# A change to a kernel

A Trainium2 kernel in raw Bass. Each change is traced through the code before it is run; then its result is given, and at the end why.

## The inputs

From the reference program:

~~~python
D_MODEL = 1024
BATCH = 1
SEQ = 1024
DEPTH = 1
DEC_BATCH = 1
DEC_SEQ = 32
PAST_LEN = 512
CHUNK = 64
D_PLE = 256
D_MIX = D_MODEL
D_A = D_MIX // 4
H_A = 4
GMLP_CHUNK = 128
D_B = D_MIX // 4
CONV_W = 3
D_C = D_MIX // 2
H_C = 4
DV_C = D_C // H_C
DK_C = DV_C // 2
GATE_RANK = 16
GATE_TAU = 16.0
D_FF = 2816
EPS = 1e-6
SPLIT_SIZES = (D_A, D_A, D_B, D_B, D_B, H_C * DK_C, H_C * DK_C, D_C, D_C, GATE_RANK)
P_TOT = sum(SPLIT_SIZES)
SPLIT_IDX = tuple(int(s) for s in np.cumsum(SPLIT_SIZES)[:-1])
kernel_name = "hybrid_streaming_gmlp_conv_gla_step"
_drawn_inputs = setup_inputs
def setup_inputs(seed: int = 0) -> dict:
    key = jax.random.key(seed)
    ks = jax.random.split(key, 32)
    def nrm(k, shape, scale=1.0):
        return jax.random.normal(k, shape, jnp.float32) * scale
    def gain(k, shape):
        return 1.0 + 0.05 * jax.random.normal(k, shape, jnp.float32)
    return {
        "x_prompt": nrm(ks[0], (BATCH, SEQ, D_MODEL)),
        "x_sample": nrm(ks[1], (DEC_BATCH, DEC_SEQ, D_MODEL)),
        "p_prompt": nrm(ks[2], (DEPTH, BATCH, SEQ, D_PLE)),
        "p_sample": nrm(ks[3], (DEPTH, DEC_BATCH, DEC_SEQ, D_PLE)),
        "state_conv": nrm(ks[4], (DEPTH, DEC_BATCH, CONV_W - 1, D_B)),
        "state_gla": nrm(ks[5], (DEPTH, DEC_BATCH, H_C, DK_C, DV_C), 0.5),
        "norm_ffn1": gain(ks[6], (DEPTH, D_MODEL)),
        "w_ffn1_gate": nrm(ks[7], (DEPTH, D_MODEL, D_FF), D_MODEL ** -0.5),
        "w_ffn1_up": nrm(ks[8], (DEPTH, D_MODEL, D_FF), D_MODEL ** -0.5),
        "w_ffn1_down": nrm(ks[9], (DEPTH, D_FF, D_MODEL), D_FF ** -0.5),
        "norm_mix": gain(ks[10], (DEPTH, D_MODEL)),
        "w_in": nrm(ks[11], (DEPTH, D_MODEL, P_TOT), D_MODEL ** -0.5),
        "w_s": nrm(ks[12], (DEPTH, H_A, GMLP_CHUNK, GMLP_CHUNK), GMLP_CHUNK ** -0.5),
        "b_s": 1.0 + 0.01 * jax.random.normal(ks[13], (DEPTH, H_A, GMLP_CHUNK), jnp.float32),
        "conv_w": nrm(ks[14], (DEPTH, CONV_W, D_B), CONV_W ** -0.5),
        "w_gate2": nrm(ks[15], (DEPTH, GATE_RANK, H_C * DK_C), GATE_RANK ** -0.5),
        "b_gate2": nrm(ks[16], (DEPTH, H_C * DK_C), 0.1),
        "gla_norm": gain(ks[17], (DEPTH, D_C)),
        "w_o": nrm(ks[18], (DEPTH, D_MIX, D_MODEL), D_MIX ** -0.5),
        "norm_ffn2": gain(ks[19], (DEPTH, D_MODEL)),
        "w_ffn2_gate": nrm(ks[20], (DEPTH, D_MODEL, D_FF), D_MODEL ** -0.5),
        "w_ffn2_up": nrm(ks[21], (DEPTH, D_MODEL, D_FF), D_MODEL ** -0.5),
        "w_ffn2_down": nrm(ks[22], (DEPTH, D_FF, D_MODEL), D_FF ** -0.5),
        "norm_ple": gain(ks[23], (DEPTH, D_MODEL)),
        "w_ple_gate": nrm(ks[24], (DEPTH, D_MODEL, D_MODEL), D_MODEL ** -0.5),
        "w_ple_proj": nrm(ks[25], (DEPTH, D_PLE, D_MODEL), D_PLE ** -0.5),
        "final_norm": gain(ks[26], (D_MODEL,)),
    }
def setup_inputs(seed=0):
    import zlib
    import numpy as np
    out = dict(_drawn_inputs(seed))
    spreads = {}
    factors = {'b_s': 8.0, 'gla_norm': 3.966, 'norm_ffn2': 3.879, 'norm_ple': 8.0}
    for name, (base, spread) in spreads.items():
        noise = np.random.default_rng([zlib.crc32(name.encode()), seed]).standard_normal(out[name].shape)
        drawn = base * np.exp(spread * noise) if base else spread * noise
        out[name] = __import__('jax').numpy.asarray(drawn.astype(out[name].dtype))
    for name, factor in factors.items():
        out[name] = (out[name] * factor).astype(out[name].dtype)
    return out
~~~

## The kernel

This version passes the check below. Parts that the changes do not touch are left out, as marked.

~~~python
from contextlib import ExitStack
import concourse.bass as bass
from concourse import mybir
P = 128
F32 = mybir.dt.float32
F32R = mybir.dt.float32r
ALU = mybir.AluOpType
ACT = mybir.ActivationFunctionType
def hybrid_trunk(nc, a, o):
    (y_prompt, y_sample, conv_prompt, gla_prompt, conv_sample, gla_sample, v_sample) = o
    depth, batch, seq, d_ple = a["p_prompt"].shape
    _, dec_batch, dec, d = a["x_sample"].shape[0:1] + a["x_sample"].shape[0:1] + a["x_sample"].shape[1:]
    assert depth == 1 and batch == 1 and dec_batch == 1
    ff = a["w_ffn1_gate"].shape[2]
    T = seq + dec
    KT = d // P
    FT = ff // P
    NB = 3
    TB = T // NB
    assert TB * NB == T and TB <= 512 and FT % 2 == 0
    NTILE = seq // P
    heads, dk, dv = a["state_gla"].shape[2:]
    L = 64
    NPAIR = heads // 2
# ... lines 25 to 30 left out
    COL_U, COL_VA, COL_B, COL_C, COL_X, COL_Q, COL_K, COL_V, COL_R = 0, 2, 4, 6, 8, 10, 12, 14, 18
# ... lines 32 to 36 left out
    HT, TQ = T // 2, T // 4
# ... lines 38 to 66 left out
    u_big = [take_unit(g) for g in g_big]
    g_r = g_big[NTILE:] + [take((SET_B, SET_A)[i % 2]) for i in range(3)]
    u_r = u_big[NTILE:] + [take_unit(g) for g in g_r[1:]]
    g_wo = [take((SET_A, SET_B)[j % 2]) for j in range(KT)]
# ... lines 71 to 77 stand in the diff
    def xg_before(norm):
        return {1: 0, 3: KT}[norm]
    NROUND = 3
    N_STATE_OUT = 9
    N_MIX_IN = GL_ROWS // rank + heads + 2
# ... lines 83 to 108 left out
    for n, (idx, only) in enumerate(order):
# ... lines 110 to 126 left out
    with ctx:
        base = (nc.sbuf_base + 63) // 64 * 64
        top = [base]
        def at(name, shape, dt=F32, offset=None):
            n = 4
            for s in shape[1:]:
                n *= s
            if offset is None:
                offset = top[0]
                top[0] += (n + 31) // 32 * 32
            return nc.alloc_sbuf_tensor_at(name, shape, dt, offset=offset)
# ... lines 138 to 144 stand in the diff
        ricol = at("ricol", [P, NTILE + 1])
        r = at("r", [P, T])
        x_at = top[0]
        x = at("x", [P, KT, T])
        late = x
        SLOT = 2 * KP * HT * 4
        OPS = top[0]
        STAGE = OPS + NPROD * SLOT
        RING = STAGE + 4 * KT * P * 4
        SPARE = RING + NPROD * 2 * KP * P * 4
        assert SPARE + 2 * KT * P * 4 + 1152 <= nc.sbuf_usable_end, (SPARE, nc.sbuf_usable_end)
# ... lines 156 to 161 left out
        WOP = 2 * KP * P * 4
# ... lines 163 to 169 left out
        wh = [at(f"wh{b}", [P, KT, P], F32R, STAGE + (2 + b) * KT * P * 4) for b in range(2)]
        wl = [at(f"wl{b}", [P, KT, P], F32R, SPARE + 1152 + b * KT * P * 4) for b in range(2)]
# ... lines 172 to 192 left out
        bias = at("bias", [P, NPAIR, P])
# ... lines 194 to 207 left out
        sq2 = at("sq2", [P, T], F32, RING + 6 * WOP)
        sq3 = [at(f"sq3{b}", [P, T], F32, OPS + (2 + b) * SLOT + HOLE) for b in range(2)]
        assert RING + 6 * WOP + T * 4 <= SPARE + P
        xh3 = at("xh3", [P, KT, T], F32R, OPS + 4 * SLOT)
        xl3 = [at("xl3a", [P, KP, T], F32R, OPS + 6 * SLOT), at("xl3b", [P, KP, T], F32R, OPS)]
        sg = at("sg", [P, T], F32, OPS + SLOT)
        top[0] = OPS + SLOT + HOLE + T * 4
        hp_hi = at("hp_hi", [P, 2, T], F32R)
        h32 = at("h32", [P, T])
        top[0] += T * 4
        hp_lo = at("hp_lo", [P, 2, T], F32R)
        wpl = at("wpl", [P, 2, d], F32R)
        tg = at("tg", [P, T])
        assert h32.manual_sbuf_range[1] <= OPS + 2 * SLOT + HOLE and top[0] <= OPS + 4 * SLOT
# ... lines 222 to 230 stand in the diff
        ws_in = st_q
        flat = mix[:].rearrange("p a b -> p (a b)")
        ZW = T + 4
        zp = flat[:, 0:2 * ZW].rearrange("p (c t) -> p c t", c=2)
        cacc = flat[:, 2 * ZW:3 * ZW - 2]
        or_tile = [at(f"or_tile{b}", [P, T], F32, RING + b * T * 4)[:, 0:seq] for b in range(2)]
        r_gate = at("r_gate", [P, T], offset=RING + 2 * T * 4)
        or_samples = at("or_samples", [P, heads, dec], F32, RING + 3 * T * 4)
        assert or_samples.manual_sbuf_range[1] <= a_t.manual_sbuf_range[1] and 3 * ZW <= 4 * T
        ps = ctx.enter_context(nc.psum_tensor("ps", [P, 8, 512], F32))
# ... lines 241 to 244 left out
        def sem(name):
            return ctx.enter_context(nc.semaphore(name))
# ... lines 247 to 357 left out
        p_lo = sem("p_lo")
        wp_hi = sem("wp_hi")
        wp_lo = sem("wp_lo")
# ... lines 361 to 378 stand in the diff
        def banks(s):
            return ps[:, SETS[s]:SETS[s] + NB, 0:TB]
        def bank_of(u, idx):
# ... lines 382 to 391 left out
        def x_block(k, t, m=None):
            cs = slice((t - 1) * HT, t * HT)
            if m is None:
# ... lines 395 to 441 left out
        def xh_of(norm, j):
            return (xh if norm == 1 else xh3)[:, j, :]
        def xl_of(norm, j):
            return xl[:, j, :] if norm == 1 else xl3[j // KP][:, j % KP, :]
        def sq_of(norm, j):
            return {1: sq1[j % 2], 2: sq2, 3: sq3[j % 2]}[norm]
        def y_out(t):
            return wpst[:, t % 2, :] if t % 4 < 2 else wst[t % 2][:].rearrange("p a b -> p (a b)")
# ... lines 450 to 452 left out
        X_BANKS = (2, 4, 0, 2, 4, 6, 2, 6, 2)
# ... lines 454 to 460 left out
        def rows_of(t):
            return slice(t * P, min(t * P + P, T))
        def rank_parts(b, m):
            return wh[b][:, :, 0:GL_ROWS].rearrange("p k (c m r) -> p k c m r", c=3, m=2)[:, :, :, m, :]
        def rank_columns(b):
            return wst[b][:, :, 0:rank].unsqueeze(2).broadcast_to([P, KT, 3, rank])
        def wait_copied(eng, n):
            by_act = sum(t < n for t in BY_ACT)
            if n > by_act:
                eng.wait_ge(xt_dve, n - by_act)
# ... lines 471 to 493 stand in the diff
            s, count = used_up(n)
            eng.wait_ge(full[s], count)
        def wait_w_pair(eng, u, n=2, i=0):
            if u == 0:
                eng.wait_ge(w0_landed[n - 1], 16)
            else:
                eng.wait_ge(wp_landed[u % 2], 16 * ((u + 1) // 2) + 16 * i)
        @block.sync
        def _(sp):
            def load(n, src, dst=None):
# ... lines 504 to 510 left out
                sp.dma_start(staged(n)[:] if dst is None else dst, src).then_inc(w_landed[b], 16)
            def column_tile(w, cs):
                return w[0, :, cs].rearrange("(k p) n -> p k n", p=P)
            def load_up(u, w, cs, i=0):
                if not (isinstance(i, int) and u + 2 * i < 2):
                    sp.wait_ge(wop_lo, nth(NPROD, u - 1, 0, i))
                sp.dma_start(wpair[u % 2][:], column_tile(w, cs)).then_inc(wp_landed[u % 2], 16)
# ... lines 518 to 536 left out
            def ffn(f, wg, wu, wd):
# ... lines 538 to 540 left out
                with sp.Fori(0, PAIRS - 1) as i:
                    cs = bass.ds(i * 2 * P + 2 * P, 2 * P)
# ... lines 543 to 557 left out
                        load_h(f, w // NQ, 0, 3)
                    load_down(u + UP_UNITS + w, wd)
                    if change:
                        load_h(f, w // NQ, 3, NPROD)
# ... lines 562 to 568 stand in the diff
            def load_x(t):
                src = a["x_prompt"][0, t * P:t * P + P, :] if t < NTILE else a["x_sample"][0]
                sp.dma_start(x_tokens(t), src).then_inc(x_in[t], 16)
            def load_first(n):
                cs = slice((n - 1) * P, n * P)
                sp.dma_start(wpair[0][:, :, cs], column_tile(ffn_w1[0], cs)).then_inc(w0_landed[n - 1], 16)
# ... lines 575 to 582 left out
            load_up(1, ffn_w1[1], slice(0, 2 * P))
# ... lines 584 to 590 left out
            tiles = [COL_VA, COL_VA + 1, COL_Q, COL_Q + 1, COL_K, COL_K + 1, COL_V, COL_V + 1,
                     COL_V + 2, COL_V + 3] + [COL_B + i for i in range(6)] + [COL_U, COL_U + 1] + \
                    [COL_R + i for i in range(heads)]
            for i, c in enumerate(tiles):
                load(u_va[0] + i, column_tile(a["w_in"], slice(c * P, c * P + P)))
                if i == 1:
# ... lines 597 to 603 left out
                    for h in range(heads):
                        sp.dma_start(bias[64 * (h % 2):64 * (h % 2) + 64, h // 2, :],
                                     a["b_s"][0, h:h + 1, :].broadcast_to([64, P])).then_inc(mix_in, 16)
# ... lines 607 to 625 left out
            for j in range(KT):
                if j == 4:
                    sp.wait_ge(state_out, 16 * N_STATE_OUT)
                    sp.wait_ge(or_full, heads + 1)
# ... lines 630 to 635 left out
                if j == 5:
                    load_up(UNITS, ffn_w2[0], slice(0, 2 * P))
            sp.wait_ge(full[g_wo[-1][0]], g_wo[-1][1] + 1)
            load_up(UNITS + 1, ffn_w2[1], slice(0, 2 * P))
# ... lines 640 to 643 left out
            for j in range(KT):
                load(u_ple[j], column_tile(a["w_ple_gate"], slice(j * P, j * P + P)))
                if j == 1:
                    sp.wait_ge(prod, made(2 * UNITS - 1, 2))
                    sp.dma_start(pnat[:, 0:NTILE, :], a["p_prompt"][0, 0].rearrange("(t p) c -> p t c", p=P)
                                 ).then_inc(p_in, 16)
                    sp.dma_start(pnat[0:dec, NTILE, :], a["p_sample"][0, 0]).then_inc(p_in, 16)
# ... lines 651 to 662 stand in the diff
                    sp.dma_start(y_sample[0], y_out(t)[P - dec:P]).then_inc(outs[t % 4], 16)
            for b in range(4):
                sp.wait_ge(outs[b], 16 * len(range(b, NTILE + 1, 4)))
            sp.wait_ge(state_out, 16 * N_STATE_OUT)
        @block.gpsimd
        def _(pool):
            def add_square(norm, j):
# ... lines 670 to 672 left out
                pool.tensor_tensor(sum_of[norm][:], sum_of[norm][:], sq_of(norm, j)[:], ALU.add
                                   ).then_inc(sq_added, 1)
            def w_sums(u, i=0):
                npair = pairs_of(u)
                m = slice(0, npair)
# ... lines 678 to 704 left out
            pool.memset(ones[:], 1.0).then_inc(ones_set, 1)
            pool.memset(eps[:], EPS).then_inc(ones_set, 1)
            pool.memset(ident[:], 0.0).then_inc(ones_set, 1)
# ... lines 708 to 788 left out
            for j in range(KT - 1):
                pool.wait_ge(ple_set, j + 1)
                pool.tensor_tensor(x[:, j, :], x[:, j, :], h32[:], ALU.add).then_inc(x_added, 1)
        @block.scalar
        def _(act):
            def split_hi(n, width=P):
# ... lines 795 to 801 left out
                if width == rank:
                    act.activation(rank_parts(b, 0), rank_columns(b), ACT.Copy).then_inc(w_hi, 1)
                else:
                    act.activation(wh[b][:], staged(n)[:], ACT.Copy).then_inc(w_hi, 1)
            def x_square(t):
# ... lines 807 to 810 left out
                act.activation(x_scratch[0:w], x_tokens(t), ACT.Square, accum_out=ss[0:w, t:t + 1]).then_inc(x_sq, 1)
# ... lines 812 to 815 left out
            def x_hi(norm, j):
                act.activation(xh_of(norm, j), x[:, j, :], ACT.Copy, scale=gain(norm, j)).then_inc(xg_hi, 1)
            def square(norm, j):
# ... lines 819 to 823 left out
                act.activation((sum_of[norm] if j == 0 else sq_of(norm, j))[:], x[:, j, :], ACT.Square,
                               scale=float(d) ** -0.5).then_inc(sq_set, 1)
            def first_norm_roots():
                act.wait_ge(x_sq, NTILE + 1)
                act.activation(rcol[:, 0:NTILE], ss[:, 0:NTILE], ACT.Sqrt, bias=eps[:], scale=1.0 / d)
                act.activation(rcol[0:dec, NTILE:NTILE + 1], ss[0:dec, NTILE:NTILE + 1], ACT.Sqrt,
                               bias=eps[0:dec], scale=1.0 / d).then_inc(rms_set, 1)
# ... lines 831 to 835 left out
            def norm_log(norm):
                act.wait_ge(r_full, norm + 1)
                act.activation(r[:, seq:T], r_sample_of(norm), ACT.Ln, bias=eps[:])
                act.activation(r[:, 0:seq].rearrange("p (b n) -> p b n", b=2),
                               ps[:, r_banks(norm):r_banks(norm) + 2, :], ACT.Ln, bias=eps[:]).then_inc(log_set, 1)
            def norm_scale(norm):
                act.wait_ge(log_set, norm)
                act.activation(r[:], r[:], ACT.Exp, scale=-0.5).then_inc(r_set, 1)
            def w_op_hi(u, idx, i=0):
                npair = pairs_of(u)
                if idx in (0, 1, 6):
                    n, k = {0: (1, 1), 1: (1, 2), 6: (2, 2)}[idx]
                    wait_w_pair(act, u, n, i)
                    src = w_block(u, n, k, npair)
                else:
                    act.wait_ge(s_sum, nth(4, u, {3: 1, 2: 2, 4: 3, 5: 4}[idx], i))
                    src = wr_raw[idx][:, 0:npair]
                if u % UNITS > 0:
                    act.wait_ge(prod, made(u - 1, idx, i))
                act.activation(wr_hi[idx][:, 0:npair], src, ACT.Copy).then_inc(wop_hi, 1)
            def x_part_hi(f, idx, m):
                k, t = {0: (1, 1), 1: (2, 1), 5: (2, 2), 7: (1, 2)}[idx]
                act.activation(x_op_hi(f, idx)[:, m, :], x_block(k, t, m), ACT.Copy,
                               scale=gain(2 * f, 2 * m + k - 1)).then_inc(xop_hi, 1)
            def y12(f, m, idx):
                act.activation(x_op_raw(f, idx)[:, m, :], x_block(1, 2, m), ACT.Copy,
                               scale=gain(2 * f, 2 * m)).then_inc(y12_set, 1)
            def t1_hi(f, m, n):
                act.wait_ge(t1_raw, n)
                act.activation(x_op_hi(f, 3)[:, m, :], x_op_raw(f, 3)[:, m, :], ACT.Copy,
                               scale=gain(2 * f, 2 * m)).then_inc(xop_hi, 1)
# ... lines 867 to 870 left out
            def t3_late_hi(m):
                act.wait_ge(t3_raw, t3_at(1, m, True))
                act.activation(x_op_hi(1, 4)[:, m, :], x_op_raw(1, 4)[:, m, :], ACT.Copy).then_inc(xop_hi, 1)
            def p_hi_round(g):
                w = min(4 * P, T - 4 * P * g)
                act.wait_ge(p_full, g + 1)
                act.activation(hp_hi[:, :, 4 * P * g:4 * P * g + w], p_ps(g)[:, :, 0:w], ACT.Copy).then_inc(p_hi, 1)
# ... lines 878 to 1056 left out
            act.activation(x_op_hi(0, 4)[:], x_op_raw(0, 4)[:], ACT.Copy).then_inc(xop_hi, 1)
# ... lines 1058 to 1083 left out
            act.activation(w2_parts, w2[0:GL_ROWS, :], ACT.Copy).then_inc(w2_set, 1)
            act.wait_ge(free[g_gl[0]], released[g_gl[0]][g_gl[1]])
            act.activation(gl_parts, gl, ACT.Copy).then_inc(gl_set, 1)
            split_hi(u_qkv[0])
            for c in range(NPAIR):
                s, use = g_z[c]
                act.wait_ge(full[s], use + 1)
                act.activation(mix[:, KE + c, :].rearrange("p (b n) -> p b n", b=NB), banks(s), ACT.Abs,
                               bias=cols[:, row_of["b_gate2"] + c:row_of["b_gate2"] + c + 1]
                               ).then_inc(z_abs, 1)
                act.wait_ge(z_abs, c + 1)
                act.activation(mix[:, KE + c, :], mix[:, KE + c, :], ACT.Exp, scale=-1.0).then_inc(z_exp, 1)
# ... lines 1096 to 1110 left out
            def mixers(p, e, w=P):
# ... lines 1112 to 1126 left out
                act.activation(wh[n % 2][:], wst[n % 2][:], ACT.Copy).then_inc(w_hi, 1)
# ... lines 1128 to 1130 left out
                act.activation(v_n[0:w, :], ps[0:w, 3, :], ACT.Copy).then_inc(v_n_set, 1)
                act.wait_ge(ln_mean, t + 1)
                act.activation(ln[0:w, 8:9], ln[0:w, 7:8], ACT.Sqrt, bias=eps[0:w]).then_inc(ln_root, 1)
# ... lines 1134 to 1147 left out
            def o_log(n):
                act.wait_ge(or_full, n + 1)
                if n == 0:
                    act.activation(or_samples[:].rearrange("p h n -> p (h n)"), ps[:, 6, 0:heads * dec], ACT.Ln,
                                   bias=eps[:]).then_inc(o_log_set, 1)
# ... lines 1153 to 1155 left out
                act.activation(or_tile[n % 2].rearrange("p (b n) -> p b n", b=2), ps[:, 6:8, :], ACT.Ln,
                               bias=eps[:]).then_inc(o_log_set, 1)
            def o_scale(n):
                act.wait_ge(o_log_set, n + 1)
                t_ = or_samples[:].rearrange("p h n -> p (h n)") if n == 0 else or_tile[n % 2]
                act.activation(t_, t_, ACT.Exp, scale=-0.5).then_inc(o_scaled, 1)
# ... lines 1162 to 1172 left out
            def y_part(k):
# ... lines 1174 to 1185 left out
                act.activation(xh[:, k, :], y_of(k), ACT.Copy).then_inc(y_hi, 1)
# ... lines 1187 to 1215 left out
            for j in range(KT):
                if 0 < j < KT - 1:
                    split_hi(u_wo[j + 1])
                if j == KT - 3:
                    act.wait_ge(state_out, 16 * N_STATE_OUT)
                    act.wait_ge(or_full, heads + 1)
# ... lines 1222 to 1258 left out
            first_sum(UNITS, 3, sr[:, 2, :])
            act.wait_ge(sq_added, (KT - 1) * 2)
            w_op_hi(UNITS, 6)
# ... lines 1262 to 1267 stand in the diff
                    p_hi_round(1)
                    act.wait_ge(p_in, 48)
                    act.activation(wph[:, :, 0:P], wpst[:, :, 0:P], ACT.Copy).then_inc(wp_hi, 1)
# ... lines 1271 to 1275 left out
                if j == 0:
                    act.activation(wph[:, :, P:d], wpst[:, :, P:d], ACT.Copy).then_inc(wp_hi, 1)
                if j < KT - 1:
                    act.wait_ge(free[SET_A], released[SET_A][g_gate[j][1]])
# ... lines 1280 to 1315 stand in the diff
                b = n % 2
                dve.wait_ge(w_hi, n + 1)
                if width == rank:
                    dve.tensor_tensor(rank_parts(b, 1), rank_columns(b), rank_parts(b, 0).bitcast(F32),
                                      ALU.subtract).then_inc(w_lo, 1)
                else:
                    dve.tensor_tensor(wl[b][:], staged(n)[:], wh[b][:].bitcast(F32), ALU.subtract
                                      ).then_inc(w_lo, 1)
            def x_lo(norm, j):
                dve.wait_ge(xg_hi, xg_before(norm) + j + 1)
                dve.scalar_tensor_tensor(xl_of(norm, j), x[:, j, :], gain(norm, j),
                                         xh_of(norm, j).bitcast(F32), ALU.mult, ALU.subtract
# ... lines 1328 to 1343 left out
            def w_op_lo(u, idx, i=0):
# ... lines 1345 to 1347 left out
                if idx in (0, 1, 6):
                    n, k = {0: (1, 1), 1: (1, 2), 6: (2, 2)}[idx]
                    src = w_block(u, n, k, npair)
                else:
                    if idx in (2, 3):
                        dve.wait_ge(s_sum, nth(4, u, 4 if idx == 2 else 2, i))
                    src = wr_raw[idx][:, m]
# ... lines 1355 to 1432 left out
            def second_sum(u, v, idx, first, i=0):
                dve.wait_ge(prod, made(u, idx, i))
                dve.wait_ge(act_rd, nth(3, v, {1: 1, 5: 2, 4: 3}[idx], i))
                dve.tensor_tensor(two(first), product_of(u, idx), two(first), ALU.add).then_inc(dve_rd, 1)
# ... lines 1437 to 1507 left out
            def h_sums(k, i=0):
# ... lines 1509 to 1511 left out
                dve.tensor_tensor(hq[:, 2, :], hq[:, 4, :], hq[:, 0, :], ALU.add).then_inc(t_set, 1)
# ... lines 1513 to 1779 left out
            def keep(use, slot):
                src = result(use)
# ... lines 1782 to 1812 left out
            for c in range(NPAIR):
# ... lines 1814 to 1819 left out
                dve.tensor_tensor_scan(mix[:, KE + c, :], reset[:], mix[:, K_ + c, :], 0.0,
                                       ALU.mult, ALU.add).then_inc(g_cum, 1)
            split_lo(u_qkv[2])
            for c in range(NPAIR):
                dve.wait_ge(e_r, 2 * c + 1)
                src = result(g_qkv[c])
# ... lines 1826 to 1829 left out
            for c in range(NPAIR):
                dve.wait_ge(e_r, 2 * c + 2)
                s, use = g_qkv[2 + c]
                src = result(g_qkv[2 + c])
# ... lines 1834 to 1849 left out
            def mixers(p, e, w=P):
# ... lines 1851 to 1868 left out
                for m in range(nblk):
                    rs = slice(L * m, min(L * m + L, w))
# ... lines 1871 to 1874 left out
                dve.reciprocal(ln[0:w, 9:10], ln[0:w, 8:9]).then_inc(ln_inv, 1)
# ... lines 1876 to 1902 left out
                dve.tensor_tensor(mix[:, VA:VA + 2, bass.ds(t * P, w)],
                                  ps[:, 3, 0:2 * P].rearrange("p (c n) -> p c n", c=2)[:, :, 0:w],
                                  bias[:, :, 0:w], ALU.add).then_inc(gm_set, 1)
# ... lines 1906 to 1921 left out
            def scale_r(h):
                src = result(g_r[h])
# ... lines 1924 to 1941 left out
            def conv(c):
                dve.wait_ge(conv_begun, c + 1)
                for m in range(1, 3):
# ... lines 1945 to 1947 left out
                    dve.scalar_tensor_tensor(cacc, zp[:, c, m:m + ZW - 2], cols[:, tap:tap + 1], cacc,
                                             ALU.mult, ALU.add).then_inc(conv_acc, 1)
# ... lines 1950 to 1972 left out
            dve.wait_ge(r_silu, heads)
# ... lines 1974 to 1977 left out
            for j in range(KT):
# ... lines 1979 to 1997 left out
                src = result(g_wo[j])
# ... lines 1999 to 2030 left out
            def p_lo_round(g):
                w = min(4 * P, T - 4 * P * g)
                cs = slice(4 * P * g, 4 * P * g + w)
                dve.wait_ge(p_hi, g + 1)
                dve.tensor_tensor(hp_lo[:, :, cs], p_ps(g)[:, :, 0:w], hp_hi[:, :, cs].bitcast(F32), ALU.subtract
                                  ).then_inc(p_lo, 1)
            def wp_part_lo(n, cs):
# ... lines 2038 to 2043 stand in the diff
                    p_lo_round(1)
                    p_lo_round(2)
                    wp_part_lo(0, slice(0, P))
# ... lines 2047 to 2052 left out
                src = result(g_gate[j])
                if j > 0:
                    dve.wait_ge(gate_sig, j)
                dve.tensor_tensor(blocks(tg[:]), src, blocks(r[:]), ALU.mult).then_inc(free[SET_A], 1)
                if j == 0:
                    wp_part_lo(1, slice(P, d))
                src = result(g_proj[j])
                dve.wait_ge(gate_sig, j + 1)
# ... lines 2061 to 2108 stand in the diff
                if use > 0:
                    pe.wait_ge(free[s], released[s][use - 1])
                else:
                    pe.wait_ge(dve_rd, drained(UNITS - 1, 6))
            def three_passes(out, w_hi_, w_lo_, x_hi_, x_lo_, blks, start, stop):
                for w_, x_ in ((w_hi_, x_hi_), (w_hi_, x_lo_), (w_lo_, x_hi_)):
                    for blk in blks:
                        last = pe.matmul(out(blk), w_, x_[:, blk * TB:blk * TB + TB],
                                         start=start and w_ is w_hi_ and x_ is x_hi_,
                                         stop=stop and w_ is w_lo_)
                return last
            def project(n, s, ready=None, hooks={}, norm=1, tell_used=False):
                pe.wait_ge(w_lo, n + 1)
                b = n % 2
                for k in range(KT):
                    if ready is not None:
# ... lines 2125 to 2278 left out
            def x_tile(t):
# ... lines 2280 to 2282 left out
                earlier = [u for u in range(t) if X_BANKS[u] == X_BANKS[t]]
                if earlier:
                    wait_copied(pe, earlier[-1] + 1)
                w = P if t < NTILE else dec
                src = x_tokens(t)
# ... lines 2288 to 2290 left out
            def rows_as_columns(n):
# ... lines 2292 to 2294 left out
                pe.transpose(ps[:, 7 if n == KT else 3, 0:n], rows[0:n, :], ident[0:n, 0:n]).then_inc(rows_t, 1)
# ... lines 2296 to 2448 left out
            def p_round(g):
# ... lines 2450 to 2453 left out
                else:
                    pe.wait_ge(p_lo, 1)
# ... lines 2456 to 2461 left out
            def ple_proj(j, blks, bank):
                for c in range(2):
                    last = three_passes(lambda blk: ps[:, bank(blk), 0:TB],
                                        wph[:, c, j * P:j * P + P], wpl[:, c, j * P:j * P + P],
                                        hp_hi[:, c, :], hp_lo[:, c, :], blks, c == 0, c == 1)
                return last
            for j in range(KT - 1):
# ... lines 2469 to 2471 left out
                project(u_ple[j], SET_A, (xg_lo, xg_before(3)) if j == 0 else None,
                        {1: lambda: p_round(0), 3: lambda: p_round(1), 5: lambda: p_round(2),
                         6: lambda: (pe.wait_ge(p_lo, 2), norm_means(3))} if j == 0 else {}, norm=3)
                if j == 0:
                    wait_free(*g_proj[0])
                    pe.wait_ge(log_set, 3)
                    pe.wait_ge(p_lo, NROUND)
                    pe.wait_ge(wp_lo, 1)
                else:
                    pe.wait_ge(ple_set, j)
                    pe.wait_ge(wp_lo, 2)
                ple_proj(j, range(NB), lambda blk: SETS[SET_B] + blk).then_inc(full[SET_B], 1)
# ... lines 2484 to 2517 stand in the diff
        "w_ffn1_gate", "w_ffn1_up", "w_ffn1_down", "norm_mix", "w_in", "w_s", "b_s", "conv_w", "w_gate2",
        "b_gate2", "gla_norm", "w_o", "norm_ffn2", "w_ffn2_gate", "w_ffn2_up", "w_ffn2_down", "norm_ple",
        "w_ple_gate", "w_ple_proj", "final_norm"]
def kernel(**inputs):
# ... lines 2522 to 2533 left out
    heads, dk, dv = inputs["state_gla"].shape[2:]
# ... lines 2535 to 2538 left out
    outs = [nc.dram_tensor(f"out_{i}", s, F32, kind="ExternalOutput").ap() for i, s in enumerate(shapes)]
# ... lines 2540 to 2542 left out
~~~

## The check

Each version is built for the chip and then run in the instruction-level simulator with its race detector on. The run must end, and the outputs must be finite and agree with the reference within bounds. A version can fail by a data race, a semaphore race, a deadlock, NaN or inf, wrong values, a read of memory that it has not written, or a refusal by the build. The simulator fills memory that was never written with NaN and refuses most reads of bytes that still belong to an earlier tile.

## Change 1, to the kernel above

~~~diff
--- before.py
+++ after.py
@@ -71,7 +71,10 @@
     u_wo = [take_unit(g) for g in g_wo]
     g_gate = [take(SET_A) for _ in range(KT)]
     g_proj = [take(SET_B, counted=False) for _ in range(KT)]
-    FIN_TILES = [range(0, TB // P), range(TB // P, 2 * TB // P), range(2 * TB // P, NTILE + 1)]
+    LAST = [slice(0, 3 * P), slice(3 * P, 6 * P), slice(6 * P, T)]
+    FIN_TILES = [range(0, 3), range(3, 6), range(6, NTILE + 1)]
+    FIN_BY_ACT = [0, 1, 3, 5, 7, NTILE]
+    FIN_BY_DVE = [2, 4, 6, NTILE]
     u_ple = [take_unit(g) for g in g_gate]
     HALF_TILES = -(-HT // P)
     BY_ACT = [1, 3, 5, 7]
@@ -138,7 +141,7 @@
         ident = at("ident", [P, P])
         ones = at("ones", [P, P])
         rows = at("rows", [P, P])
-        cols = at("cols", [P, 48])
+        cols = at("cols", [P, 56])
         eps = at("eps", [P, 1])
         ss = at("ss", [P, NTILE + 1])
         rcol = at("rcol", [P, NTILE + 1])
@@ -222,9 +225,9 @@
         pnat = at("pnat", [P, NTILE + 1, d_ple], F32, RING)
         wpst = at("wpst", [P, 2, d], F32, RING + 3 * WOP)
         wph = at("wph", [P, 2, d], F32R, RING + 5 * WOP)
-        g_final = at("g_final", [P, d], F32, RING)
-        token_scratch = at("token_scratch", [P, d], F32, RING + d * 4)
-        assert (NTILE + 1) * d_ple * 4 <= 3 * WOP and 2 * d * 4 <= 2 * WOP
+        fin_acc = at("fin_acc", [P, T], F32, RING)
+        fin_sq = at("fin_sq", [P, T], F32, RING + T * 4)
+        assert (NTILE + 1) * d_ple * 4 <= 3 * WOP and 2 * T * 4 <= 3 * WOP
         gl = mix[0:GL_ROWS, V_, :]
         gl_parts = at("gl_parts", [P, T], F32R, offset=st_a.manual_sbuf_range[0])[0:GL_ROWS]
         w2_parts = at("w2_parts", [P, 2 * P], F32R, offset=v_n.manual_sbuf_range[0])[0:GL_ROWS]
@@ -361,18 +364,18 @@
         gate_sig = sem("gate_sig")
         ple_set = sem("ple_set")
         x_added = sem("x_added")
-        gf_in = sem("gf_in")
         last_gate = sem("last_gate")
         last_proj = sem("last_proj")
         last_scaled = sem("last_scaled")
-        last_sig = sem("last_sig")
-        last_ple = sem("last_ple")
         last_added = sem("last_added")
-        fin_full = sem("fin_full")
-        fin_sq = sem("fin_sq")
+        sq_summed = sem("sq_summed")
+        sq_and_gain = sem("sq_and_gain")
+        fin_mean = sem("fin_mean")
         fin_root = sem("fin_root")
         fin_inv = sem("fin_inv")
-        fin_set = sem("fin_set")
+        fin_full = sem("fin_full")
+        fin_act = sem("fin_act")
+        fin_dve = sem("fin_dve")
         outs = [sem(f"outs{i}") for i in range(4)]
         state_out = sem("state_out")
         block = ctx.enter_context(nc.Block())
@@ -471,23 +474,38 @@
             if by_act:
                 eng.wait_ge(xt_act, by_act)
         def fin_bank(t):
-            return (6, 0, 2, 6, 0, 4, 2, 6, 0)[t]
+            return (6, 0, 2, 6, 0, 2, 6, 0, 4)[t]
         def fin_ps(t):
             return ps[:, fin_bank(t):fin_bank(t) + 2, :]
+        def fin_means(tiles):
+            return ps[:, 4 if tiles[0] in FIN_TILES[1] else 5, 500 + tiles[0]:500 + tiles[-1] + 1]
+        def wait_evicted(eng, t):
+            if t in FIN_BY_ACT:
+                eng.wait_ge(fin_act, FIN_BY_ACT.index(t) + 1)
+            if t in FIN_BY_DVE:
+                eng.wait_ge(fin_dve, FIN_BY_DVE.index(t) + 1)
+        def blk_of(t):
+            return min(t // 3, NB - 1)
+        def fin_columns(t):
+            if t < NTILE:
+                return slice(t * P, t * P + P)
+            return slice(T - P, T)
         def fin_row(t):
             return slice(0, P) if t < NTILE else slice(P - dec, P)
         def blocks(t):
             return t.rearrange("p (b n) -> p b n", b=NB)
         ROWS = [("norm_ffn1", KT), ("norm_mix", KT), ("norm_ffn2", KT), ("norm_ple", KT),
-                ("gla_norm", heads), ("conv_w", 6), ("state_conv", 4), ("b_gate2", 2)]
+                ("gla_norm", heads), ("conv_w", 6), ("state_conv", 4), ("b_gate2", 2), ("final_norm", KT)]
         row_of, n_rows = {}, 0
         for name, n in ROWS:
             row_of[name] = n_rows
             n_rows += n
-        assert n_rows <= 48
+        assert n_rows <= 56
         GAIN = [row_of[n] for n in ("norm_ffn1", "norm_mix", "norm_ffn2", "norm_ple")]
         def gain(norm, j):
             return cols[:, GAIN[norm] + j:GAIN[norm] + j + 1]
+        def final_gain(j):
+            return cols[:, row_of["final_norm"] + j:row_of["final_norm"] + j + 1]
         def wait_used(eng, n):
             if n < 2:
                 return
@@ -562,7 +580,9 @@
             ffn_w1 = (a["w_ffn1_gate"], a["w_ffn1_up"], a["w_ffn1_down"])
             ffn_w2 = (a["w_ffn2_gate"], a["w_ffn2_up"], a["w_ffn2_down"])
             def load_row(name, n, signal):
-                v = a[name][0] if name != "state_conv" else a[name][0, 0]
+                v = a[name]
+                if name != "final_norm":
+                    v = v[0] if name != "state_conv" else v[0, 0]
                 v = v.rearrange("w (c p) -> (w c) p", p=P) if len(v.shape) == 2 else \
                     v.rearrange("(c p) -> c p", p=P)
                 sp.dma_start(rows[row_of[name]:row_of[name] + n, :], v).then_inc(signal, 16)
@@ -651,12 +671,8 @@
                     sp.wait_ge(prod, made(2 * UNITS - 1, 4))
                     sp.dma_start(wpst[:], a["w_ple_proj"][0].rearrange("(k p) n -> p k n", p=P)
                                  ).then_inc(p_in, 16)
-                if j == 3:
-                    sp.wait_ge(p_lo, NROUND)
-                    sp.dma_start(g_final[:], a["final_norm"].rearrange("(o n) -> o n", o=1)
-                                 .broadcast_to([P, d])).then_inc(gf_in, 16)
             for t in range(NTILE + 1):
-                sp.wait_ge(fin_set, t + 1)
+                wait_evicted(sp, t)
                 if t < NTILE:
                     sp.dma_start(y_prompt[0, t * P:t * P + P, :], y_out(t)).then_inc(outs[t % 4], 16)
                 else:
@@ -1262,6 +1278,14 @@
             t4_hi(1)
             first_gate_end(1)
             ffn_rest(1)
+            def final_square(j):
+                act.wait_ge(x_added, j + 1)
+                if j == 0:
+                    act.wait_ge(p_lo, NROUND)
+                if j > 1:
+                    act.wait_ge(sq_summed, j - 1)
+                act.activation(fin_acc[:] if j == 0 else fin_sq[:], x[:, j, :], ACT.Square, scale=float(d) ** -0.5)
+                act.activation(x[:, j, :], x[:, j, :], ACT.Copy, scale=final_gain(j)).then_inc(sq_and_gain, 1)
             for j in range(KT):
                 if j == 0:
                     p_hi_round(0)
@@ -1280,36 +1304,51 @@
                     if j > 0:
                         act.wait_ge(ple_set, j)
                     act.activation(sg[:], tg[:], ACT.Sigmoid).then_inc(gate_sig, 1)
+                if j > 0:
+                    final_square(j - 1)
             def last_sigmoid(blk):
-                cs = slice(blk * TB, blk * TB + TB)
+                cs = LAST[blk]
                 if blk == 0:
                     act.wait_ge(ple_set, KT - 1)
                 act.wait_ge(last_scaled, blk + 1)
-                act.activation(sg[:, cs], tg[:, cs], ACT.Sigmoid).then_inc(last_sig, 1)
-            def token_square(t):
+                act.activation(sg[:, cs], tg[:, cs], ACT.Sigmoid).then_inc(gate_sig, 1)
+            def last_square(blk):
+                if blk == 0:
+                    act.wait_ge(sq_summed, KT - 2)
+                act.wait_ge(last_added, 2 * blk + 1)
+                act.activation(fin_sq[:, LAST[blk]], x[:, KT - 1, LAST[blk]], ACT.Square, scale=float(d) ** -0.5
+                               ).then_inc(sq_and_gain, 1)
+            def y_rows(t):
                 rs = fin_row(t)
                 act.wait_ge(fin_full, t + 1)
-                if t > 0:
-                    act.wait_ge(fin_sq, t)
-                act.activation(token_scratch[rs], fin_ps(t)[rs], ACT.Square, accum_out=ss[rs, t:t + 1]
-                               ).then_inc(fin_sq, 1)
-            def token_root(t):
-                rs = fin_row(t)
-                act.wait_ge(fin_sq, t + 1)
-                act.activation(rcol[rs, t:t + 1], ss[rs, t:t + 1], ACT.Sqrt, bias=eps[rs], scale=1.0 / d
+                act.wait_ge(fin_inv, blk_of(t) + 1)
+                if t > 3:
+                    act.wait_ge(outs[t % 4], 16 * (t // 4))
+                if t < NTILE:
+                    act.activation(y_out(t)[rs].rearrange("p (b n) -> p b n", b=2), fin_ps(t)[rs], ACT.Copy,
+                                   scale=ricol[rs, t:t + 1]).then_inc(fin_act, 1)
+                else:
+                    act.activation(y_out(t)[rs, d // 2:d], ps[rs, fin_bank(t) + 1, :], ACT.Copy,
+                                   scale=ricol[rs, t:t + 1]).then_inc(fin_act, 1)
+            def y_root(blk):
+                tiles = FIN_TILES[blk]
+                act.wait_ge(fin_mean, blk + 1)
+                act.activation(rcol[:, tiles[0]:tiles[-1] + 1], fin_means(tiles), ACT.Sqrt, bias=eps[:]
                                ).then_inc(fin_root, 1)
             last_sigmoid(0)
+            last_square(0)
             last_sigmoid(1)
-            for t in FIN_TILES[0]:
-                token_square(t)
-            for t in FIN_TILES[0]:
-                token_root(t)
-            token_square(FIN_TILES[1][0])
+            last_square(1)
+            y_root(0)
+            y_rows(0)
+            y_rows(1)
             last_sigmoid(2)
-            for t in range(FIN_TILES[1][0], NTILE):
-                token_root(t)
-                token_square(t + 1)
-            token_root(NTILE)
+            y_root(1)
+            last_square(2)
+            y_rows(3)
+            y_root(2)
+            for t in (5, 7, NTILE):
+                y_rows(t)
         @block.vector
         def _(dve):
             def split_lo(n, width=P):
@@ -2038,6 +2077,11 @@
                 dve.wait_ge(wp_hi, n + 1)
                 dve.tensor_tensor(wpl[:, :, cs], wpst[:, :, cs], wph[:, :, cs].bitcast(F32), ALU.subtract
                                   ).then_inc(wp_lo, 1)
+            def final_square_added(j):
+                dve.wait_ge(sq_and_gain, j + 1)
+                if j > 1:
+                    dve.wait_ge(sq_summed, j - 1)
+                dve.tensor_tensor(fin_acc[:], fin_acc[:], fin_sq[:], ALU.add).then_inc(sq_summed, 1)
             for j in range(KT):
                 if j == 0:
                     p_lo_round(0)
@@ -2061,48 +2105,66 @@
                 if j > 0:
                     dve.wait_ge(x_added, j)
                 dve.tensor_tensor(blocks(h32[:]), src, blocks(sg[:]), ALU.mult).then_inc(ple_set, 1)
+                if j > 1:
+                    final_square_added(j - 1)
             def last_gate_scaled(blk):
-                cs = slice(blk * TB, blk * TB + TB)
+                cs = LAST[blk]
                 dve.wait_ge(last_gate, blk + 1)
                 if blk == 0:
                     dve.wait_ge(gate_sig, KT - 1)
-                dve.tensor_tensor(tg[:, cs], ps[:, 2 * blk, 0:TB], r[:, cs], ALU.mult
+                dve.tensor_tensor(tg[:, cs], ps[:, 2 * blk, 0:cs.stop - cs.start], r[:, cs], ALU.mult
                                   ).then_inc(last_scaled, 1)
             def last_tile_added(blk):
-                cs = slice(blk * TB, blk * TB + TB)
+                cs = LAST[blk]
                 dve.wait_ge(last_proj, blk + 1)
-                dve.wait_ge(last_sig, blk + 1)
+                dve.wait_ge(gate_sig, KT + blk)
                 if blk == 0:
                     dve.wait_ge(x_added, KT - 1)
-                dve.tensor_tensor(h32[:, cs], ps[:, 2 * blk + 1, 0:TB], sg[:, cs], ALU.mult
-                                  ).then_inc(last_ple, 1)
-                dve.wait_ge(last_ple, blk + 1)
+                dve.tensor_tensor(h32[:, cs], ps[:, 2 * blk + 1, 0:cs.stop - cs.start], sg[:, cs], ALU.mult
+                                  ).then_inc(ple_set, 1)
+                dve.wait_ge(ple_set, KT + blk)
                 dve.tensor_tensor(x[:, KT - 1, cs], x[:, KT - 1, cs], h32[:, cs], ALU.add
                                   ).then_inc(last_added, 1)
-            def y_inverse(t):
-                rs = fin_row(t)
-                dve.wait_ge(fin_root, t + 1)
-                dve.reciprocal(ricol[rs, t:t + 1], rcol[rs, t:t + 1]).then_inc(fin_inv, 1)
+                dve.wait_ge(last_added, 2 * blk + 1)
+                dve.tensor_scalar(h32[:, cs], x[:, KT - 1, cs], final_gain(KT - 1), None, ALU.mult
+                                  ).then_inc(last_added, 1)
+            def last_square_added(blk):
+                cs = LAST[blk]
+                dve.wait_ge(sq_and_gain, KT + blk)
+                dve.tensor_tensor(fin_acc[:, cs], fin_acc[:, cs], fin_sq[:, cs], ALU.add).then_inc(sq_summed, 1)
+            def y_inverse(blk):
+                tiles = FIN_TILES[blk]
+                cs = slice(tiles[0], tiles[-1] + 1)
+                dve.wait_ge(fin_root, blk + 1)
+                dve.reciprocal(ricol[:, cs], rcol[:, cs]).then_inc(fin_inv, 1)
             def y_rows(t):
                 rs = fin_row(t)
-                dve.wait_ge(fin_inv, t + 1)
+                dve.wait_ge(fin_full, t + 1)
+                dve.wait_ge(fin_inv, blk_of(t) + 1)
                 if t > 3:
                     dve.wait_ge(outs[t % 4], 16 * (t // 4))
-                dve.scalar_tensor_tensor(y_out(t)[rs].rearrange("p (b n) -> p b n", b=2), fin_ps(t)[rs],
-                                         ricol[rs, t:t + 1], g_final[rs].rearrange("p (b n) -> p b n", b=2),
-                                         ALU.mult, ALU.mult).then_inc(fin_set, 1)
-            for blk in range(NB):
-                last_gate_scaled(blk)
-                last_tile_added(blk)
-                if blk == 1:
-                    dve.wait_ge(gf_in, 16)
-                    for t in FIN_TILES[0]:
-                        y_inverse(t)
-                    for t in FIN_TILES[0]:
-                        y_rows(t)
-            for t in range(FIN_TILES[1][0], NTILE + 1):
-                y_inverse(t)
-                y_rows(t)
+                if t < NTILE:
+                    dve.tensor_scalar(y_out(t)[rs].rearrange("p (b n) -> p b n", b=2), fin_ps(t)[rs],
+                                      ricol[rs, t:t + 1], None, ALU.mult).then_inc(fin_dve, 1)
+                else:
+                    dve.tensor_scalar(y_out(t)[rs, 0:d // 2], ps[rs, fin_bank(t), :],
+                                      ricol[rs, t:t + 1], None, ALU.mult).then_inc(fin_dve, 1)
+            last_gate_scaled(0)
+            last_tile_added(0)
+            final_square_added(KT - 2)
+            last_square_added(0)
+            last_gate_scaled(1)
+            last_tile_added(1)
+            last_square_added(1)
+            y_inverse(0)
+            y_rows(2)
+            last_gate_scaled(2)
+            last_tile_added(2)
+            y_inverse(1)
+            y_rows(4)
+            y_inverse(2)
+            y_rows(6)
+            y_rows(NTILE)
         @block.tensor
         def _(pe):
             def wait_free(s, use):
@@ -2484,34 +2546,62 @@
             def out_tile(t):
                 earlier = [u for u in range(t) if fin_bank(u) == fin_bank(t)]
                 if earlier:
-                    pe.wait_ge(fin_set, earlier[-1] + 1)
-                t0 = t * P if t < NTILE else T - P
+                    wait_evicted(pe, earlier[-1])
+                if t == 0:
+                    pe.wait_ge(sq_and_gain, KT - 1)
+                pe.wait_ge(last_added, 2 * blk_of(t) + 2)
                 for j in range(KT):
-                    last = pe.transpose(fin_ps(t)[:, j // 4, j % 4 * P:j % 4 * P + P], x[:, j, t0:t0 + P],
-                                        ident[:])
+                    src = x[:, j, fin_columns(t)] if j < KT - 1 else h32[:, fin_columns(t)]
+                    last = pe.transpose(fin_ps(t)[:, j // 4, j % 4 * P:j % 4 * P + P], src, ident[:])
                 last.then_inc(fin_full, 1)
+            def mean_squares(blk):
+                if blk < NB - 1:
+                    pe.wait_ge(sq_summed, KT - 2 + blk + 1)
+                else:
+                    pe.wait_ge(sq_and_gain, KT + blk)
+                for t in FIN_TILES[blk]:
+                    out = fin_means([t])
+                    last = pe.matmul(out, fin_acc[:, fin_columns(t)], ones[:, 0:1], start=True, stop=blk < NB - 1)
+                    if blk == NB - 1:
+                        last = pe.matmul(out, fin_sq[:, fin_columns(t)], ones[:, 0:1], start=False, stop=True)
+                last.then_inc(fin_mean, 1)
+            def last_passes(blk, bank, w_hi_, w_lo_, x_hi_, x_lo_, start, stop):
+                cs = LAST[blk]
+                for w_, x_ in ((w_hi_, x_hi_), (w_hi_, x_lo_), (w_lo_, x_hi_)):
+                    last = pe.matmul(ps[:, bank, 0:cs.stop - cs.start], w_, x_[:, cs],
+                                     start=start and w_ is w_hi_ and x_ is x_hi_, stop=stop and w_ is w_lo_)
+                return last
             wait_free(*g_gate[KT - 1])
             n = u_ple[KT - 1]
             pe.wait_ge(w_lo, n + 1)
             for blk in range(NB):
                 for k in range(KT):
                     if blk == NB - 1 and k == KT // 2:
-                        pe.wait_ge(last_added, blk)
-                        out_tile(FIN_TILES[1][0])
-                    last = three_passes(lambda blk: ps[:, 2 * blk, 0:TB], wh[n % 2][:, k, :], wl[n % 2][:, k, :],
-                                        xh_of(3, k), xl_of(3, k), (blk,), k == 0, k == KT - 1)
+                        pe.wait_ge(ple_set, KT + 1)
+                        out_tile(2)
+                    last = last_passes(blk, 2 * blk, wh[n % 2][:, k, :], wl[n % 2][:, k, :],
+                                       xh_of(3, k), xl_of(3, k), k == 0, k == KT - 1)
                 last.then_inc(last_gate, 1)
                 if blk == 0:
                     pe.wait_ge(ple_set, KT - 1)
-                ple_proj(KT - 1, (blk,), lambda blk: 2 * blk + 1).then_inc(last_proj, 1)
-                if blk > 0:
-                    if blk == 1:
-                        pe.wait_ge(x_added, KT - 1)
-                    pe.wait_ge(last_added, blk)
-                    for t in FIN_TILES[blk - 1][blk - 1:]:
-                        out_tile(t)
-            pe.wait_ge(last_added, NB)
-            for t in FIN_TILES[NB - 1]:
+                if blk == NB - 1:
+                    pe.wait_ge(fin_root, 1)
+                for c in range(2):
+                    last = last_passes(blk, 2 * blk + 1, wph[:, c, d - P:d], wpl[:, c, d - P:d],
+                                       hp_hi[:, c, :], hp_lo[:, c, :], c == 0, c == 1)
+                last.then_inc(last_proj, 1)
+                if blk == 1:
+                    mean_squares(0)
+                    out_tile(0)
+                    out_tile(1)
+            pe.wait_ge(last_scaled, NB)
+            mean_squares(1)
+            for t in FIN_TILES[1]:
+                out_tile(t)
+            mean_squares(2)
+            for t in FIN_TILES[2]:
+                if t == NTILE:
+                    pe.wait_ge(fin_root, NB)
                 out_tile(t)
     return nc
 _INS = ["x_prompt", "x_sample", "p_prompt", "p_sample", "state_conv", "state_gla", "norm_ffn1",
~~~

### Trace

1. Hunks in order.
- `LAST` splits T into 0:384, 384:768, 768:1056. `FIN_TILES` becomes 0-2, 3-5, 6-8. Evictions are shared by `FIN_BY_ACT` and `FIN_BY_DVE`.
- `cols` grows from 48 to 56 columns, and `ROWS` gains `final_norm`.
- `fin_acc` and `fin_sq` replace `g_final` and `token_scratch` at RING.
- Semaphores: 12 old ones become 12 new or reused ones.
- `fin_bank`, `fin_means`, `wait_evicted`, `fin_columns` and `final_gain` are new or changed. `load_row` takes the 1-D vector. SP drops the `g_final` load and waits per evictor.
- ACT gains `final_square`, `last_square`, `y_root` and `y_rows`. DVE gains the square sums and a gained copy into `h32`, and its `y_rows` is rewritten. PE gains `mean_squares` and `last_passes`.

2. Sizes. T = 1056, KT = 8, KP = 4 (inferred from `xl3[j // KP]` over two tiles), WOP = 4096. `fin_acc` and `fin_sq` take 2*4224 = 8448 bytes, at most 12288, so they stay below `wpst` at RING+3*WOP. The row count is 32+4+6+4+2 = 48, plus 8 = 56, which the new assert allows. SBUF grows by 32 bytes, and the total cannot be formed from the printed lines. The widest new matmul is 384 fp32, inside one 512-column bank.

3. Who fills the eight new columns? `load_row` has a branch for `final_norm`, and "(c p) -> c p" gives [8,128]. The calls, the wait count and the copy into `cols` are left out. `rows_as_columns(n)` handles a general n. The edited branch suggests a loop over `ROWS`, but that is not shown.

4. Does the first write to `fin_acc` hit live `pnat`? `final_square(0)` waits `p_lo` at `NROUND`. `p_lo_round` reads the PSUM results of the transposes that consumed `pnat`, so all reads are over.

5. ACT square loop. At j=1, `final_square(0)` waits `x_added` 1, squares x[:,0] into `fin_acc`, then scales x in place and brings `sq_and_gain` to 1. At j=4, `final_square(3)` waits `x_added` 4 and `sq_summed` 2, which frees `fin_sq` after the sum for tile 2. At j=7, `final_square(6)` waits `x_added` 7 and `sq_summed` 5. The increment sits only on the second activation; ScalarE is strict FIFO and `norm_log` has the same two-instruction form. The read of x stands ahead of the in-place write on ACT, with no wait between them. Nothing later needs unscaled x[:,0..6]: `xh3`, `xl3` and the norm-3 sums are consumed before the first `ple_set`.

6. DVE sums. The loop does 1..5, then `final_square_added(KT - 2)` does 6, giving `sq_summed` 6. This assumes the loop leaves before its tail at j = 7, as the `ple_set` count of 7 also requires. Does `last_square_added(0)` read `fin_acc` unfenced just after `final_square_added(6)`? The Trainium skill, in the VectorE perf modes page, warns that DRAIN does not protect a same-engine read-after-write. The line waits `sq_and_gain` 8, whose increment comes from `last_square(0)`, itself behind `act.wait_ge(sq_summed, KT - 2)`. The chain through ACT therefore orders it. `last_square_added(1)` touches 384:768, covered by the same wait.

7. Counts by block. `gate_sig` is 7 after the loop, then 8, 9, 10, against waits KT+blk = 8, 9, 10. `ple_set` goes 7, then 8, 9, 10, likewise. `last_added` goes 1/2, 3/4, 5/6; the wait 2*blk+1 precedes the read of x into `h32`, so both the RAW on x and the reuse of `h32` are fenced. `h32` is free of Pool after `x_added` 7.

8. PSUM banks on PE. Block gates use banks 0, 2, 4 and projections 1, 3, 5.
- `mean_squares(0)` writes bank 5, columns 500-502, after `ple_set` 7 has released the older projection. The block-2 projection into bank 5 first waits `fin_root` 1, so the root has been read.
- `out_tile(0)` uses banks 6-7, released by the earlier `log_set` 3 and `p_lo` waits. `out_tile(1)` uses 0-1 and needs `last_added` 2, after both DVE reads.
- `out_tile(2)` uses 2-3 and waits `ple_set` 9, the read of bank 3; the bank 2 read precedes it on DVE.
- `mean_squares(1)` writes bank 4, columns 503-505, after `last_scaled` 3. `mean_squares(2)` writes bank 5, columns 506-508, after `sq_and_gain` 10, which follows `last_added` 5 and so the DVE read of bank 5.
- Tile 8 takes 4-5 after `fin_root` 3.
Tiles 3, 4, 5, 6, 7 wait for tiles 0, 1, 2, 3, 4: `fin_act` 1, `fin_act` 2, `fin_dve` 1, `fin_act` 3, `fin_dve` 2. Each matches the order of calls.

9. Accumulation bits. In `mean_squares(2)` tile 6 starts, then adds; tile 7's start clears bank bits only after tile 6's pair is complete, and data stays. Nothing accumulates in bank 4 or 5 while a mean starts there: the block-2 gate is finished before `mean_squares(1)`, and `out_tile(2)` in mid-chain starts only in banks 2-3.

10. Means. `fin_acc[:, cols]` as stationary and `ones[:, 0:1]` moving give one sum per token, [128,1]. The squares carry d**-0.5, so the sum is the mean and `y_root` adds eps. Block 2 adds `fin_sq` by PE instead of DVE, and `fin_acc` there holds tiles 0-6, fenced by the earlier `sq_summed` 8. Tile 8 spans 928:1056, so its 32 sample rows land on partitions 96-127, as `fin_row` selects. x[:,7] stays unscaled, while the transpose takes the gained `h32`; the others take scaled x after `sq_and_gain` 7.

11. Can the tail lock? ACT `y_root(0)` needs `fin_mean` 1, which needs `sq_summed` 7, which DVE reaches before block 1. DVE `y_rows(2)` needs `fin_full` 3, issued by PE mid-block 2 before its `fin_root` wait. `y_root(1)` needs `last_scaled` 3 and `sq_summed` 8, both earlier on DVE. `last_square(2)` needs `last_added` 5. PE reaches `mean_squares(2)` after tiles 3-5, needing only `fin_act` 2 and `fin_dve` 1. `out_tile(6)` needs ACT `y_rows(3)`, placed before `y_root(2)`. Every wait points backwards.

12. Output slots. Tiles 4-7 wait `outs[t % 4]` 16; tile 8 waits 32 on both engines. ACT writes columns 512:1024 from bank 5 and DVE 0:512 from bank 4, with no shared bank or bytes. SP waits `fin_act` 6 and `fin_dve` 4. `wpst` and `wst` have no readers left, since PE waited `wp_lo` and `w_lo` before `fin_full`.

13. Operands. `final_gain` and `ricol` are [P,1] pointer scalars. The DVE instructions read at most one PSUM tensor, outputs are fp32, and slices at partition 96 match between source, scalar and destination.

14. Weighing. No fault emerges from the printed lines. The riskiest new access is the DVE read-after-write on `fin_acc`, closed by `act.wait_ge(sq_summed, KT - 2)` together with `dve.wait_ge(sq_and_gain, KT + blk)`. The residual doubt is the unseen loading and copying of the `final_norm` rows. The forecast is that the version passes.

Verdict before the run: it passes the check (chance of passing: 86 in 100).

### Result

The version passed the check. It also gave the right result on a Trainium2 chip.

## Why change 1 passed

A near version failed with a data race:

~~~text
PsumBankConflict: PSUM bank conflict (core 0): PE WRITE(ps) and the earlier Activation READ(ps) both use PSUM bank 5, partitions 0-31, and nothing orders them: the earlier instruction is Activation instruction #1019 and engine PE is only synchronized with Activation instructions through #1018.
Prior Instruction I-2438 : ACT Activation wait:S[fin_mean]>=1 out=[dt.float32@rcol_55_set:[[9, 128], [1, 3]]] in=[dt.float32@ps_set+3060:[[4096, 128], [1, 3]], dt.float32@eps_53_set:[[1, 128], [1, 1]], 1, 0] func=ActivationFunctionType.Sqrt  update:S[fin_root]++1
[cut]
~~~

From that version to this one:

~~~diff
--- before.py
+++ after.py
@@ -479,5 +479,5 @@
             return ps[:, fin_bank(t):fin_bank(t) + 2, :]
         def fin_means(tiles):
-            return ps[:, 5, 500 + tiles[0]:500 + tiles[-1] + 1]
+            return ps[:, 4 if tiles[0] in FIN_TILES[1] else 5, 500 + tiles[0]:500 + tiles[-1] + 1]
         def wait_evicted(eng, t):
             if t in FIN_BY_ACT:
@@ -2578,5 +2578,5 @@
                 for k in range(KT):
                     if blk == NB - 1 and k == KT // 2:
-                        mean_squares(1)
+                        pe.wait_ge(ple_set, KT + 1)
                         out_tile(2)
                     last = last_passes(blk, 2 * blk, wh[n % 2][:, k, :], wl[n % 2][:, k, :],
@@ -2595,4 +2595,6 @@
                     out_tile(0)
                     out_tile(1)
+            pe.wait_ge(last_scaled, NB)
+            mean_squares(1)
             for t in FIN_TILES[1]:
                 out_tile(t)
~~~

Bank 5 is the tight place. `mean_squares(0)` puts its sums in columns 500 to 502 of that bank, and ACT's `y_root(0)` reads them while PE works on block 2. PE's next write there is the block 2 projection, held by `pe.wait_ge(fin_root, 1)`. `mean_squares(1)` now stands after that wait and goes to bank 4, after `pe.wait_ge(last_scaled, NB)`, when DVE has read the block 2 gate. `mean_squares(2)` returns to bank 5 behind `sq_and_gain` 10, which follows the projection's read. Tile 8 takes banks 4 and 5 only after `fin_root` 3.

The near version kept every mean in bank 5 and issued `mean_squares(1)` in the middle of block 2, before the `fin_root` wait. Its message names an ACT `Sqrt` read at `ps_set+3060`, which is 5*512+500, three columns wide, waiting `fin_mean` 1: this is `y_root(0)`. The PE instruction is cut from the message, but the code leaves only a matmul of `mean_squares(1)`: between `mean_squares(0)` and the `fin_root` wait, the near version's other PE writes go to banks 0 to 4, 6 and 7. Its columns start at 503, so no byte overlaps. The rule comes from the message and from the Trainium skill's PSUM page: two engines' accesses to one bank and quadrant need an order even at disjoint columns.

The trace in hindsight. The forecast was right. Step 8 decided it: it placed the means in banks 5, 4 and 5 and found the `fin_root` 1, `last_scaled` 3 and `sq_and_gain` 10 waits. Step 14 ranked the `fin_acc` sum as riskiest; the near failure was in bank 5, which step 8 had closed.

Step 11 is false in "needing only fin_act 2 and fin_dve 1": tiles 3 to 5 also wait `last_added` 4. DVE meets that in block 1, so no cycle follows.

Step 5 is false where it says that `xh3` and `xl3` "are consumed before the first `ple_set`": `last_passes` still reads both for the last gate tile. They are separate copies, so scaling x in place does not change them.

Step 3 left the loading of `final_norm` open on left-out lines, and the pass settles it. Steps 2 (KP and the space total), 6 (the loop's exit at j = 7) and 8 (earlier users of banks 6 and 7) also rested partly on left-out lines.

To carry over. When small results are parked in spare columns of a PSUM bank that another engine reads, check that every later PE write to that bank, at any column, waits for that read; moving such a write earlier can put it ahead of the wait.
